# A change to a kernel

A Trainium2 kernel in raw Bass. Each change is traced through the code before it is run; then its result is given, and at the end why.

## The inputs

From the reference program:

~~~python
D_MODEL = 1024
BATCH = 1
SEQ = 512
DEPTH = 1
DEC_BATCH = 8
DEC_SEQ = 8
PAST_LEN = 256
PAGE_SIZE = 128
N_HEADS = 8
N_KV = 2
GROUP = N_HEADS // N_KV
HEAD_DIM = 64
ATTN_W = N_HEADS * HEAD_DIM
KV_W = N_KV * HEAD_DIM
CMP_LEN = 32
CMP_STRIDE = 16
SEL_LEN = 64
N_SEL = 8
WINDOW = 512
Q_BLOCK = 128
FORCE_BONUS = 1000.0
CONV_CH = D_MODEL // 2
CONV_WIDTH = 31
D_FF = 2816
FFN_CONV_WIDTH = 3
IN_W = ATTN_W + 6 * KV_W + 3 * N_HEADS + 2 * CONV_CH + 2 * D_MODEL
EPS = 1e-6
NEG = -1e30
TINY = 1e-30
kernel_name = "nsa_conformer_gated_hybrid_step"
~~~

The reference program's inputs, by name, type and shape:

~~~text
x_prompt: float32 [1, 512, 1024]
x_sample: float32 [8, 8, 1024]
cache_kv: float32 [1, 20, 128, 4, 2, 64]
state_kv_win: float32 [1, 8, 256, 2, 2, 64]
state_conv: float32 [1, 8, 30, 512]
state_ffn: float32 [1, 8, 2, 5632]
page_table: int32 [8, 2]
norm_mix_pre: float32 [1, 1024]
norm_mix_post: float32 [1, 1024]
norm_ffn_pre: float32 [1, 1024]
norm_ffn_post: float32 [1, 1024]
w_in: float32 [1, 1024, 4376]
w_phi_k: float32 [1, 2048, 64]
b_phi_k: float32 [1, 64]
w_phi_v: float32 [1, 2048, 64]
b_phi_v: float32 [1, 64]
w_attn_out: float32 [1, 512, 1024]
conv_w: float32 [1, 31, 512]
conv_b: float32 [1, 512]
conv_ln_g: float32 [1, 512]
conv_ln_b: float32 [1, 512]
w_conv_out: float32 [1, 512, 1024]
w_out: float32 [1, 1024, 1024]
w_up: float32 [1, 1024, 5632]
ffn_conv_w: float32 [1, 3, 5632]
ffn_conv_b: float32 [1, 5632]
w_down: float32 [1, 2816, 1024]
~~~

## The kernel

This version passes the check below. Parts that the changes do not touch are left out, as marked.

~~~python
from contextlib import ExitStack
import concourse.bass as bass
from concourse import mybir
F32 = mybir.dt.float32
F32R = mybir.dt.float32r
BF16 = mybir.dt.bfloat16
I32 = mybir.dt.int32
ALU = mybir.AluOpType
ACT = mybir.ActivationFunctionType
AX = mybir.AxisListType
P = 128
D = 1024
KT = D // P
SEQ = 512
DB, DT = 8, 8
NS = DB * DT
NT = SEQ + NS
TT = 5
HALF = NT // 2
PAST = 256
PAGE = 128
NPG = DB * PAST // PAGE
HEADS, KVH, G, HD = 8, 2, 4, 64
CL, CS = 32, 16
NCP = (SEQ - CL) // CS + 1
NCS = (PAST + DT - CL) // CS + 1
CC_T = SEQ + DB * PAST
NCALL = (CC_T - CL) // CS + 1
CH = 512
CT = CH // P
CW = 31
HIST = CW - 1
SB_S = HIST + DT
EXT = HIST + SEQ + DB * SB_S
FF = 2816
FT = FF // P
FW = 3
UEXT = 2 + SEQ + DB * (2 + DT)
CEXT = UEXT - 2
EPS = 1e-6
NEG = -1e30
TINY = 1e-30
OFF_KV = 512
OFF_GATE = OFF_KV + 6 * 128
OFF_GLU = OFF_GATE + 24
OFF_MRG = OFF_GLU + 2 * CH
IN_W = OFF_MRG + 2 * D
ROWS = [P] * 4 + [NS]
P_FW = 0
P_CW = P_FW + FW * 2 * FT
P_FB = P_CW + CW * CT
P_CB = P_FB + 2 * FT
P_GPRE = P_CB + CT
P_GFFN = P_GPRE + KT
P_LNG = P_GFFN + KT
P_LNB = P_LNG + CT
P_ALL = P_LNB + CT
S_GLU = 0
S_KV = S_GLU + 2 * CT
S_Q = S_KV + 6
S_GATE = S_Q + 4
S_G1 = S_GATE + 1
S_G0 = S_G1 + KT
S_MRG = S_G0 + KT
S_OUT = S_MRG + KT
S_UP = S_OUT + KT
S_DOWN = S_UP + 2 * FT
S_END = S_DOWN + FT
KV_SLOT = (2, 3, 0, 4, 1, 5)
S_CMP_K = S_KV + 1
S_CST = S_KV + 4
S_TOK = S_Q
S_GTOK = S_G1 + 1
S_GSEL = S_G1 + 3
S_VC = S_G1 + 5
LN_MEAN, LN_XC, LN_SQ, LN_VAR, LN_TAKE = (13, 29), (14, 30), (15, 31), (45, 47), (46, 48)
SEQ_GROUPS = [(0, 3), (3, 3), (6, 2)]
AHEAD = 1
def slot_dmas(s):
    if S_Q <= s < S_GATE:
        return 2
    if S_MRG <= s < S_OUT:
        return 3
    return 1
def raw_value(s):
    return 16 * sum(slot_dmas(x) for x in range(s % 2, s + 1, 2))
UNITS = [(4 + hf, 0, g, c) for hf in range(2) for c in (0, 1, 2) for g in range(KVH)]
UNITS += [(i, r, g, c) for i in (3, 2, 1, 0) for r in range(G) for c in (1, 2) for g in range(KVH)]
NU = len(UNITS)
NPAIR = NU // 2
LAST = [max(n for n, u in enumerate(UNITS) if u[0] == q) for q in range(6)]
LN_ADD = (4, 6, 8, 36, 38, 40)
LN_ROOT, LN_NORM, LN_SWISH = NU, NU, NU + 6
FIRST = [min(n for n, u in enumerate(UNITS) if u[0] == q) for q in range(6)]
def taps_by(s, s0):
    done = sum(3 if t < S_G1 else 2 for t in range(s0, s))
    return CW * done // (3 * (S_G1 - s0) + 2 * KT)
def place(q):
    return 5 - q if q < 4 else q - 4
FILL = [(2, 2)] * 6 + [(1, 1)] * 16 + [(2, 1), (2, 1), (2, 0)] * 2 + [(2, 2)] * 10 + [(4, 4), (2, 2), (2, 2)]
def fill_at(p, place):
    x = sum(a + b for a, b in FILL[:p])
    return (x, x + FILL[p][0]) if place == 0 else (x + FILL[p][0], x + sum(FILL[p]))
FILL_END = [min(p for p in range(len(FILL)) if fill_at(p, 1)[1] >= 8 * (j + 1)) for j in range(2 * KT)]
assert sum(a + b for a, b in FILL) == 16 * KT and len(FILL) == NPAIR + 3
assert all(fill_at(p, 1)[1] == 8 * (j + 1) for j, p in enumerate(FILL_END))
def width(n):
    q, _, _, c = UNITS[n]
    return (q + 1) * P if q < 4 else (DB * NCS if c == 0 else PAST + NS)
def build_layer(nc, x_prompt, x_sample, cache_kv, state_kv_win, state_conv, state_ffn, page_table,
# ... lines 111 to 116 left out
    with ctx:
        base = (nc.sbuf_base + 63) // 32 * 32
        def at(name, shape, dt, col):
            return nc.alloc_sbuf_tensor_at(name, shape, dt, offset=base + 4 * col)
        A = 0
        B = A + 2 * KT * NT
        C = B + 6 * 1024
        DD = C + 4 * NT
        E = DD + 6 * NT
        FV = E + TT * 768
        GK = FV + NPG * P
        H = GK + 2 * DB * PAST
        I = H + NPG * P
        J = I + 4096 + 2 * CC_T + 2 * 768
        K = J + CT * EXT + CT * NT + 8
# ... lines 132 to 138 left out
        qT = at("qT", [P, G, NT], F32, C)
# ... lines 140 to 161 left out
        sc = at("sc", [P, HEADS, NCP], F32, I + 9728)
# ... lines 163 to 201 left out
        used = [K]
        def small(name, shape, dt=F32):
            cols = 1
            for d in shape[1:]:
                cols *= d
            if dt == BF16:
                cols = (cols + 1) // 2
            t = at(name, shape, dt, used[0])
            used[0] += (cols + 7) // 8 * 8
            return t
# ... lines 212 to 218 left out
        rsel = small("rsel", [P, G])
        cneg = small("cneg", [P, 4, NCP])
        c01 = small("c01", [P, 4, NCP])
        mean_w = small("mean_w", [P, P])
        par = small("par", [P, P_ALL])
        bphi = small("bphi", [P, 2])
        ss = small("ss", [P, TT])
        ssh = small("ssh", [P, 2, TT])
        rstd = small("rstd", [P, TT])
        nmax = small("nmax", [P, NU])
        esum = small("esum", [P, NU])
        rinv = small("rinv", [P, NU])
        gtok = small("gtok", [P, TT, 24])
        gsel4 = small("gsel4", [P, 2, 6, G])
        gsel = small("gsel", [P, 2, 6])
        kcmp = small("kcmp", [P, NCP + DB * NCS])
        vcmpT = small("vcmpT", [P, NCP + DB * NCS])
        vcp = small("vcp", [NCP, P])
        vcs = small("vcs", [DB * NCS, P])
        qs = small("qs", [P, 2, P])
        cmax = small("cmax", [P, HEADS])
        csum = small("csum", [P, HEADS])
        cgate = small("cgate", [P, HEADS])
        ptab = small("ptab", [1, NPG], I32)
        pT3 = at("pT3", [P, 512], F32, used[0])
        sfT = small("sfT", [P, 2 * FT, 2 * DB])
        pT_at = [pT[:, 0, :], pT[:, 1, :], pT[:, 2, :], pT3[:, :]]
        assert base + 4 * used[0] <= nc.sbuf_usable_end, (base + 4 * used[0], nc.sbuf_usable_end)
        ps = ctx.enter_context(nc.psum_tensor("ps", [P, 8, 512], F32))
        pf = ps[:, :, :].rearrange("p b n -> p (b n)")
        LO = 512 - HALF
        def pair(q, a=0, b=NT, m=P):
            return pf[0:m, 1024 * q + LO + a:1024 * q + LO + b]
        def sem(name):
            return ctx.enter_context(nc.semaphore(name))
        raw_in = [sem("raw_in0"), sem("raw_in1")]
        hi_done = sem("hi_done")
        lo_done = sem("lo_done")
        slot_used = sem("slot_used")
        par_in = sem("par_in")
        scv_in = sem("scv_in")
        x_in = [sem(f"x_in{i}") for i in range(TT)]
        ptab_in = sem("ptab_in")
        bphi_in = sem("bphi_in")
        page_in = [sem("page_in0"), sem("page_in1")]
        phi_in = sem("phi_in")
        pool_init = sem("pool_init")
        const_ok = sem("const_ok")
        par_t = sem("par_t")
        par_ok = sem("par_ok")
# ... lines 269 to 288 left out
        kv_ok = sem("kv_ok")
        cc_ok = sem("cc_ok")
        q_ok = sem("q_ok")
        gt_ok = sem("gt_ok")
        mid_t = sem("mid_t")
        gtok_ok = sem("gtok_ok")
        g1_ok = sem("g1_ok")
        g0_full = sem("g0_full")
        g0_ev = sem("g0_ev")
        ktok_t = sem("ktok_t")
        ktok_ok = sem("ktok_ok")
        cst_t = sem("cst_t")
        cst_ok = sem("cst_ok")
        cst_out = sem("cst_out")
        kv_out = sem("kv_out")
        win_out = sem("win_out")
        cmp_mm = sem("cmp_mm")
        cmp_ok = sem("cmp_ok")
        vc_t = sem("vc_t")
        vc_ok = sem("vc_ok")
        rsel_ok = sem("rsel_ok")
        gsel_mm = sem("gsel_mm")
        gsel_ok = sem("gsel_ok")
        qs_ok = sem("qs_ok")
        s_full = sem("s_full")
        nmax_ok = sem("nmax_ok")
        exp_ok = sem("exp_ok")
        rinv_ok = sem("rinv_ok")
        scaled = sem("scaled")
        pt_full = sem("pt_full")
        pt_part = sem("pt_part")
        pt_ok = sem("pt_ok")
        pt_odd = sem("pt_odd")
        pt_half = sem("pt_half")
        pv_done = sem("pv_done")
        cs_half = sem("cs_half")
        cs_full = sem("cs_full")
        cs_step = sem("cs_step")
        ce_in = sem("ce_in")
        ce_ok = sem("ce_ok")
        pc_ok = sem("pc_ok")
        pct_full = sem("pct_full")
        pct_ok = sem("pct_ok")
        oh_ok = sem("oh_ok")
        ol_ok = sem("ol_ok")
        ln_mean = sem("ln_mean")
        ln_sum = sem("ln_sum")
        ln_xc = sem("ln_xc")
        ln_sq = sem("ln_sq")
        ln_var = sem("ln_var")
        ln_step = sem("ln_step")
        ln_rs = sem("ln_rs")
        ln_xn = sem("ln_xn")
        silu_ok = sem("silu_ok")
# ... lines 343 to 409 left out
        def out_w(st):
            if st < 2:
                b = (S_OUT + st) % 2
                return wh[:, b, :], wl[:, b, :]
            if st < 4:
                return wo1[:, st - 2, 0, :], wo1[:, st - 2, 1, :]
            if st < 6:
                return wo2[:, st - 4, 0, :], wo2[:, st - 4, 1, :]
            return wo3[:, st - 6, :], wo3[:, 2, :] if st == 6 else wo4[:, :]
        def out_ps(i):
            q = 1024 * (i if i < 4 else 2)
            return pf[0:ROWS[i], q:q + D]
        def z2_ps(i):
            q = 1024 * (0, 1, 3, 1, 3)[i]
            return pf[:, q:q + KT * ROWS[i]].rearrange("p (k t) -> p k t", t=ROWS[i])
        def z2_piece(n):
            i, a, b, h, c0 = ((0, 0, P, 0, 0), (1, 0, P, 0, P), (2, 0, 32, 0, 2 * P), (2, 32, P, 1, 0),
                              (3, 0, P, 1, 96), (4, 0, NS, 1, 96 + P))[n]
            return i, z2_ps(i)[:, :, a:b], z2[:, h, 0, :, c0:c0 + b - a], z2[:, h, 1, :, c0:c0 + b - a]
        def tap(c, l, part):
            w = par[:, P_CW + l * CT + c:P_CW + l * CT + c + 1]
            if part == 0:
                return w, ext[:, c, l:l + SEQ], yc[:, c, 0:SEQ]
            return (w, ext[:, c, HIST + SEQ:EXT].rearrange("p (b t) -> p b t", t=SB_S)[:, :, l:l + DT],
                    yc[:, c, SEQ:NT].rearrange("p (b t) -> p b t", t=DT))
# ... lines 435 to 440 left out
            def ring_free(s):
                sp.wait_ge(hi_done, s - 1)
                sp.wait_ge(lo_done, s - 1)
            def col_tile(s, v, c0, n=P):
                if s >= 2:
                    ring_free(s)
                dst = rawk[:, s % 2] if n == P else raw[:, s % 2, 0:KT * n].rearrange("p (k n) -> p k n", n=n)
                sp.dma_start(dst, v[:, :, c0:c0 + n]).then_inc(raw_in[s % 2], 16)
# ... lines 449 to 497 left out
        def _(pool):
            pool.sem_inc(h_mul, AHEAD)
            pool.dma_start(ptab[:, :], page_table.rearrange("b j -> (b j)").unsqueeze(0)).then_inc(ptab_in, 16)
            init = [0]
            def fill(t, v):
                pool.wait_ge(pool_init, init[0])
                nc.gpsimd.memset(t, v).then_inc(pool_init, 1)
                init[0] += 1
            def select(t, op, fillv, b0, pattern, cm):
                pool.wait_ge(pool_init, init[0])
                nc.gpsimd.affine_select(out=t, in_=t, compare_op=op, fill=fillv, base=b0, pattern=pattern,
                                        channel_multiplier=cm).then_inc(pool_init, 1)
                init[0] += 1
            fill(ident[:, :], 0.0)
            select(ident[:, :], ALU.not_equal, 1.0, 0, [[-1, P]], 1)
            pool.wait_ge(pool_init, init[0])
            nc.gpsimd.tensor_copy(identb[:, :], ident[:, :]).then_inc(const_ok, 1)
            pool.wait_ge(ptab_in, 16)
            def load_page(n):
                if n >= 2:
                    pool.wait_ge(past_t, n - 1)
                    pool.wait_ge(vcopy, 2 * (n - 1))
                pg = pool.value_load(ptab[0:1, n:n + 1], min_val=0, max_val=cache_kv.shape[1] - 1)
                pool.dma_start(page[:, n % 2, 0:512], cache_v[bass.ds(pg, 1)].rearrange("a t n -> (a t) n"))\
                    .then_inc(page_in[n % 2], 16)
                pool.dma_start(page[:, n % 2, 512:768], swin_v[n]).then_inc(page_in[n % 2], 16)
            load_page(0)
            load_page(1)
            fill(causal[:, :], 0.0)
            select(causal[:, :], ALU.is_ge, NEG, 0, [[-1, P]], 1)
            fill(rowsel[:, :, :], 1.0)
            for g in range(KVH):
                select(rowsel[g * HD:(g + 1) * HD, :, :].rearrange("k h p -> k (h p)"), ALU.is_equal, 0.0, 0,
                       [[-DT, DB], [0, G], [-1, DT]], 1)
            fill(newmask[:, :], 0.0)
            for g in range(KVH):
                rows = slice(g * HD, (g + 1) * HD)
                select(newmask[rows, :], ALU.is_ge, NEG, 0, [[-1, NS]], 1)
                select(newmask[rows, :], ALU.is_ge, NEG, DT - 1, [[DT, DB], [0, DT]], -1)
            fill(cmpmask[:, :], 0.0)
            for g in range(KVH):
                rows = slice(g * HD, (g + 1) * HD)
                select(cmpmask[rows, :], ALU.is_ge, NEG, 0, [[-DT, DB], [0, NCS]], 1)
                select(cmpmask[rows, :], ALU.is_ge, NEG, DT - 1, [[DT, DB], [0, NCS]], -1)
            fill(rselT[:, :], 1.0)
            select(rselT[:, :], ALU.is_equal, 0.0, 0, [[0, 4], [-1, G], [0, DT]], 1)
            fill(cneg[:, :, :], 0.0)
            select(cneg[:, :, :], ALU.is_ge, NEG, 1 - CL, [[P, 4], [-CS, NCP]], 1)
            fill(c01[:, :, :], 1.0)
            select(c01[:, :, :], ALU.is_ge, 0.0, 1 - CL, [[P, 4], [-CS, NCP]], 1)
            fill(phi[:, :, :], 0.0)
            pool.wait_ge(pool_init, init[0])
            nc.gpsimd.memset(mean_w[:, :], 1.0 / CH).then_inc(const_ok, 1)
            def load_phi(w):
                for g in range(KVH):
                    pool.dma_start(phi[g * HD:(g + 1) * HD, :, g * HD:(g + 1) * HD],
                                   w[0].rearrange("(l h) e -> h l e", h=HD)).then_inc(phi_in, 16)
            load_phi(w_phi_k)
            for g in range(KVH):
                for q, b in enumerate((b_phi_k, b_phi_v)):
                    pool.dma_start(bphi[g * HD:(g + 1) * HD, q:q + 1], b[0].unsqueeze(1)).then_inc(bphi_in, 16)
            for n in range(NPG):
                pool.wait_ge(page_in[n % 2], 32 * (n // 2 + 1))
                nc.gpsimd.tensor_copy(vsel[:, n, :], page[:, n % 2, 384:512]).then_inc(vcopy, 1)
                nc.gpsimd.tensor_copy(vwin[:, n, :], page[:, n % 2, 640:768]).then_inc(vcopy, 1)
                if n + 2 < NPG:
                    load_page(n + 2)
            pool.dma_start(wins_v[:, 0:PAST, :], state_kv_win[0].rearrange("b t a g h -> b t (a g h)"))\
                .then_inc(win_out, 16)
            for j in range(2):
# ... lines 568 to 572 left out
            for l in range(1, CW):
                pool.wait_ge(conv_prod, 2 * (l + 1))
                if l > 1:
                    pool.wait_ge(conv_3, l - 1)
                nc.gpsimd.tensor_tensor(yc[:, CT - 1, :], yc[:, CT - 1, :], cprod[:, l % 3, :], ALU.add)\
                    .then_inc(conv_3, 1)
            pool.wait_ge(gsel_ok, 1)
            for n, (q, r, g, c) in enumerate(UNITS):
# ... lines 581 to 585 left out
                if n in LN_ADD:
# ... lines 587 to 597 left out
                    nc.gpsimd.tensor_tensor(lnv[:, :], src[:, 0, :] if j % 3 == 0 else lnv[:, :], src[:, j % 3 + 1, :],
                                            ALU.add).then_inc(ln_sum, 1)
            pool.wait_ge(c_step, 2 * CT)
            pool.wait_ge(m_attn, 1)
# ... lines 602 to 636 left out
        def _(act):
# ... lines 638 to 648 left out
            def hi(s):
                act.wait_ge(raw_in[s % 2], raw_value(s))
                if s >= 2:
                    act.wait_ge(slot_used, s - 1)
                n = KT * 24 if s == S_GATE else 1024
                nc.scalar.copy(wh[:, s % 2, 0:n], raw[:, s % 2, 0:n]).then_inc(hi_done, 1)
            for t in range(TT + 1):
                if t < TT:
# ... lines 657 to 667 left out
            hi(0)
            hi(1)
            act.wait_ge(par_ok, 2)
            act.wait_ge(sq_done, TT)
            for k in range(KT):
                act.wait_ge(z_full, k + 1)
                nc.scalar.activation(zh[:, k, :], pf[:, 1024 * (k % 4):1024 * (k % 4) + NT], ACT.Copy,
                                     scale=par[:, P_GPRE + k:P_GPRE + k + 1]).then_inc(zhi_ok, 1)
            def cmp_bias(j):
                dst = (kcmp, vcmpT)[j]
                act.wait_ge(cmp_mm, j + 1)
                bk = 4
                nc.scalar.activation(dst[:, 0:NCP], ps[:, bk, 0:NCP], ACT.Identity, bias=bphi[:, j:j + 1])\
                    .then_inc(cmp_ok, 1)
                nc.scalar.activation(
                    dst[:, NCP:].rearrange("p (b n) -> p b n", n=NCS),
                    ps[:, bk, SEQ // CS:SEQ // CS + DB * PAST // CS].rearrange("p (b n) -> p b n", b=DB)[:, :, 0:NCS],
                    ACT.Identity, bias=bphi[:, j:j + 1]).then_inc(cmp_ok, 1)
            def state_rows_out():
                act.wait_ge(vcopy, 2 * NPG)
                act.wait_ge(cst_t, 1)
                nc.scalar.copy(cst[96:96 + HIST, 2, :], ps[0:HIST, 5, :]).then_inc(cst_ok, 1)
                for q, (_, nb) in enumerate(SEQ_GROUPS):
                    act.wait_ge(cst_t, q + 2)
                    nc.scalar.copy(cst[0:nb * SB_S, q, :], ps[0:nb * SB_S, (6, 7, 4)[q], :]).then_inc(cst_ok, 1)
                act.wait_ge(cst_ok, 4)
                act.dma_start(conv_prompt[0, 0], cst[96:96 + HIST, 2, :]).then_inc(cst_out, 16)
                for b in range(DB):
                    r0 = (b % 3) * SB_S + DT
                    act.dma_start(conv_sample[0, b], cst[r0:r0 + HIST, b // 3, :]).then_inc(cst_out, 16)
            def kv_rows(i):
                act.wait_ge(ktok_t, i + 1)
                b0 = (6 if i < 4 else 4) * 512
                nc.scalar.copy(ktok[0:ROWS[i], i, :], pf[0:ROWS[i], b0:b0 + 768]).then_inc(ktok_ok, 1)
            def kv_rows_out(i):
                act.wait_ge(ktok_ok, i + 1)
                act.dma_start(kvp_v[i * P:(i + 1) * P, :], ktok[:, i, 0:512]).then_inc(kv_out, 16)
                act.dma_start(winp_v[i * P:(i + 1) * P, :], ktok[:, i, 512:768]).then_inc(kv_out, 16)
# ... lines 706 to 722 left out
            def cmp_exp(i):
                act.wait_ge(ce_in, i + 1)
                if i >= 1:
                    act.wait_ge(pc_ok, i)
                nc.scalar.activation(se[:, :, :], sc[:, :, :], ACT.Exp).then_inc(ce_ok, 1)
            for s in range(S_G0):
                act.wait_ge(slot_used, s + 1)
# ... lines 730 to 737 left out
                elif s < S_Q:
                    nc.scalar.copy(kvT[:, KV_SLOT[s - S_KV], :], pair(e % 2)).then_inc(kv_ok, 1)
                elif s < S_GATE:
                    nc.scalar.mul(qT[:, s - S_Q, :], pair(e % 2), HD ** -0.5).then_inc(q_ok, 1)
                elif s == S_GATE:
                    nc.scalar.activation(gT[:, :], pair(e % 2, m=24), ACT.Sigmoid).then_inc(gt_ok, 1)
# ... lines 744 to 762 left out
                if s == S_GATE:
                    act.wait_ge(q_ok, G)
                    nc.scalar.copy(qs[:, :, :].rearrange("p h (b r t) -> p (h b) r t", r=G, t=DT),
                                   qT[:, :, SEQ:NT].rearrange("p r (b t) -> p b r t", t=DT)).then_inc(qs_ok, 1)
                if s == S_GTOK:
                    act.wait_ge(mid_t, 1)
                    nc.scalar.copy(gtok[:, 0:4, :], ps[:, 5, 0:96].rearrange("p (i c) -> p i c", c=24))\
                        .then_inc(gtok_ok, 1)
                    nc.scalar.copy(gtok[0:NS, 4, :], ps[0:NS, 5, 96:120]).then_inc(gtok_ok, 1)
                if s == S_VC:
                    act.wait_ge(vc_t, 1)
                    nc.scalar.copy(vcp[:, :], ps[0:NCP, 6, 256:256 + P]).then_inc(vc_ok, 1)
                    nc.scalar.copy(vcs[:, :], ps[0:DB * NCS, 6, 384:384 + P]).then_inc(vc_ok, 1)
            def gate_out(j):
                t = j // 2
# ... lines 778 to 785 left out
                else:
                    act.wait_ge(pv_done, LAST[5] + 1)
                nc.scalar.copy(g0_at[t][:, (j % 2) * HALF:(j % 2 + 1) * HALF], ps[:, 3, 0:HALF]).then_inc(g0_ev, 1)
            act.wait_ge(cst_out, 16 * (1 + DB))
            act.wait_ge(conv_3, CW - 1)
            for n in range(NU + 7):
                if n < NU:
# ... lines 793 to 795 left out
                    nc.scalar.activation(probs_at[n % 4][:, 0:width(n)], ps[:, n % 3, 0:width(n)], ACT.Exp,
                                         bias=nmax[:, n:n + 1], accum_out=esum[:, n:n + 1]).then_inc(exp_ok, 1)
                m = n - 4
                if 0 <= m < NU and m % 2:
# ... lines 800 to 803 left out
                    if q < 4:
                        nc.scalar.copy(pT_at[m % 4][:, 0:width(m)], ps[:, 4 + m % 2, 0:width(m)]).then_inc(pt_odd, 1)
                    elif c == 0:
                        nc.scalar.copy(pT_at[m % 4][0:DB * NCS, 0:P], ps[0:DB * NCS, 4 + m % 2, 0:P])\
                            .then_inc(pt_odd, 1)
                    else:
                        nc.scalar.copy(pT_at[m % 4][:, 0:PAST], ps[:, 4 + m % 2, 0:PAST]).then_inc(pt_half, 1)
                        nc.scalar.copy(pT_at[m % 4][0:NS, PAST:PAST + P], ps[0:NS, 4 + m % 2, PAST:PAST + P])\
                            .then_inc(pt_odd, 1)
# ... lines 813 to 855 left out
            def gate_0(m):
                if m >= 2:
                    act.wait_ge(m_sum, m - 1)
                nc.scalar.activation(ms[:, m % 2, 0, :], g0_at[m], ACT.Sigmoid).then_inc(m_sig, 1)
# ... lines 860 to 866 left out
            for st in range(2, 8):
                s = S_OUT + st
                act.wait_ge(raw_in[s % 2], raw_value(s))
                act.wait_ge(slot_used, S_MRG)
                nc.scalar.copy(out_w(st)[0], raw[:, s % 2, :]).then_inc(hi_done, 1)
            def square(i, half, s_end, junk_i, done):
                if half == 1 and i < TT - 1:
                    act.wait_ge(o_tile if s_end == S_UP else d_tile, i + 1)
                else:
                    act.wait_ge(slot_used, s_end)
                m = ROWS[i]
                nc.scalar.activation(junk_i[0:m], ps[0:m, (half * TT + i) % 8, :], ACT.Square,
                                     accum_out=ssh[0:m, half, i:i + 1]).then_inc(done, 1)
            def square_out(i):
                act.wait_ge(o_tile, i + 1)
                m = ROWS[i]
                nc.scalar.activation(hb[0:m, i, :], out_ps(i), ACT.Square, accum_out=ss[0:m, i:i + 1]).then_inc(o_sq, 1)
            def root_out(i):
                act.wait_ge(rs2_step, 2 * i + 2)
                m = ROWS[i]
                nc.scalar.activation(rstd[0:m, i:i + 1], ss[0:m, i:i + 1], ACT.Sqrt).then_inc(rs2, 1)
            def square_x1(i):
                act.wait_ge(x1_ok, i + 1)
                m = ROWS[i]
                nc.scalar.activation(hb[0:m, i, :], x1[0:m, i, :], ACT.Square,
                                     accum_out=ss[0:m, i:i + 1]).then_inc(sq3, 1)
            def root_x1(i):
                act.wait_ge(rs3_step, 2 * i + 2)
                m = ROWS[i]
                nc.scalar.activation(rstd[0:m, i:i + 1], ss[0:m, i:i + 1], ACT.Sqrt).then_inc(rs3, 1)
            def z2_high(n):
                i, src, high, _ = z2_piece(n)
                act.wait_ge(z2_full, i + 1)
                if n < 3:
                    act.wait_ge(slot_used, S_OUT + 4)
                else:
                    act.wait_ge(o_tile, TT)
                if n == 3:
                    act.wait_ge(z2_ok, 3)
                nc.scalar.copy(high, src).then_inc(z2_hi, 1)
            for t in range(6):
                if t < 3:
# ... lines 909 to 931 left out
            with act.Fori(0, FT) as i:
                for j in range(2):
                    b = (S_UP + j) % 2
                    act.wait_ge(raw_in[b], 16 * i + raw_value(S_UP + j + 2))
                    act.wait_ge(slot_used, 2 * i + (S_UP + j + 1))
                    nc.scalar.copy(wh[:, b, :], raw[:, b, :]).then_inc(hi_done, 1)
                    act.wait_ge(cv_step, 6 * i + AHEAD)
                    nc.scalar.copy(u[:, j, 2:2 + SEQ], pair(j, 0, SEQ)).then_inc(u_ev[j], 1)
                    nc.scalar.copy(u[:, j, 2 + SEQ:UEXT].rearrange("p (b t) -> p b t", t=DT + 2)[:, :, 2:DT + 2],
                                   pair(j, SEQ, NT).rearrange("p (b t) -> p b t", t=DT)).then_inc(u_ev[j], 1)
                act.wait_ge(cv_step, 6 * i + 3 + AHEAD)
                nc.scalar.activation(cv[:, 0, :], cv[:, 0, :], ACT.Gelu_apprx_tanh).then_inc(act_ok, 1)
            for kc in range(FT // 2):
                hi(S_DOWN + kc + 2)
                for q in range(2 * kc, min(2 * kc + 2, 11)):
                    act.wait_ge(ul_t, q + 1)
                    nc.scalar.copy(ustage[:, q * 512:(q + 1) * 512], ps[0:18, 5 + q % 3, :]).then_inc(ul_ev, 1)
            act.wait_ge(ffn_out, 32)
            act.wait_ge(gp2_in, 16)
            def root4(i):
                act.wait_ge(rs4_step, 2 * i + 2)
                m = ROWS[i]
                nc.scalar.activation(rstd[0:m, i:i + 1], ss[0:m, i:i + 1], ACT.Sqrt).then_inc(rs4, 1)
# ... lines 955 to 966 left out
        def _(dve):
            def lo(s):
                dve.wait_ge(hi_done, s + 1)
                n = KT * 24 if s == S_GATE else 1024
                nc.vector.tensor_tensor(wl[:, s % 2, 0:n], raw[:, s % 2, 0:n], wh[:, s % 2, 0:n].bitcast(F32),
                                        ALU.subtract).then_inc(lo_done, 1)
# ... lines 973 to 1005 left out
            def past(n):
                dve.wait_ge(past_t, n + 1)
                bk = 4 + n % 4
                a0 = (SEQ + n * P) // CS
                for j in range(2):
                    nc.vector.tensor_copy(cc[:, j, :, a0:a0 + P // CS],
                                          ps[:, bk, j * P:(j + 1) * P].rearrange("p (a s) -> p s a", s=CS))\
                        .then_inc(past_ev, 1)
                nc.vector.tensor_copy(kpast[:, :, n * P:(n + 1) * P],
                                      ps[:, bk, 256:512].rearrange("p (j t) -> p j t", j=2)).then_inc(past_ev, 1)
            def conv_taps(done, tiles, l0, l1):
                for l in range(l0, l1):
                    for part in range(2):
                        for n, c in enumerate(tiles):
                            w, src, dst = tap(c, l, part)
                            if l == 0:
                                if part == 0 and n == 0:
                                    dve.wait_ge(hist_ok, 2 * CT)
                                    dve.wait_ge(ext0, 1)
                                    dve.wait_ge(glu_p, tiles[-1] + 1)
                                    dve.wait_ge(glu_ok, tiles[-1] + 1)
                                nc.vector.tensor_scalar(dst, src, w, par[:, P_CB + c:P_CB + c + 1], ALU.mult,
                                                        ALU.add).then_inc(done, 1)
                            else:
                                dve.wait_ge(done, (2 * (l - 1) + part) * len(tiles) + n + 1)
                                nc.vector.scalar_tensor_tensor(dst, src, w, dst, ALU.mult, ALU.add)\
                                    .then_inc(done, 1)
            cstep = [0]
            def link(ins):
                cstep[0] += 1
                ins.then_inc(cs_step, 1)
                dve.wait_ge(cs_step, cstep[0])
            def cmp_soft(i):
                dve.wait_ge(cs_full, i + 1)
                link(nc.vector.tensor_tensor(
                    sc[:, :, :], ps[:, 7, 0:HEADS * 32].rearrange("p (h n) -> p h n", n=32)[:, :, 0:NCP],
                    cneg[:, 3 - i, :].unsqueeze(1).broadcast_to([P, HEADS, NCP]), ALU.add))
                link(nc.vector.tensor_reduce(cmax[:, :], sc[:, :, :], AX.X, ALU.max))
                nc.vector.tensor_tensor(sc[:, :, :], sc[:, :, :],
                                        cmax[:, :].unsqueeze(2).broadcast_to([P, HEADS, NCP]),
                                        ALU.subtract).then_inc(ce_in, 1)
            def cmp_norm(i):
                dve.wait_ge(ce_ok, i + 1)
                if i >= 1:
                    dve.wait_ge(pct_full, 2 * i)
                link(nc.vector.tensor_tensor(se[:, :, :], se[:, :, :],
                                             c01[:, 3 - i, :].unsqueeze(1).broadcast_to([P, HEADS, NCP]), ALU.mult))
                link(nc.vector.tensor_reduce(csum[:, :], se[:, :, :], AX.X, ALU.add))
                link(nc.vector.tensor_scalar(csum[:, :], csum[:, :], TINY, None, ALU.max))
                link(nc.vector.reciprocal(csum[:, :], csum[:, :]))
                link(nc.vector.tensor_tensor(cgate[:, :], csum[:, :], gtok[:, 3 - i, 0:HEADS], ALU.mult))
                nc.vector.tensor_tensor(sm[:, :, :], se[:, :, :],
                                        cgate[:, :].unsqueeze(2).broadcast_to([P, HEADS, NCP]),
                                        ALU.mult).then_inc(pc_ok, 1)
            def cmp_turn(i, hf):
                dve.wait_ge(pct_full, 2 * i + hf + 1)
                if i >= 2:
                    dve.wait_ge(pv_done, LAST[3 - (i - 2)] + 1)
                nc.vector.tensor_copy(pcT[:, i % 2, 4 * hf:4 * hf + 4, :].rearrange("p h t -> p (h t)"),
                                      ps[0:NCP, 7, :]).then_inc(pct_ok, 1)
            for s in range(S_G0):
                if s < S_G0 - 1:
# ... lines 1068 to 1087 left out
                if s == S_GSEL:
# ... lines 1089 to 1091 left out
                    for hf in range(2):
                        nc.vector.tensor_tensor(
                            gsel4[:, hf], ps[:, 5, 128 + 32 * hf:128 + 32 * hf + 24].rearrange("p (c r) -> p c r", r=G),
                            rsel[:, :].unsqueeze(1).broadcast_to([P, 6, G]), ALU.mult).then_inc(rsel_ok, 1)
                    dve.wait_ge(rsel_ok, 3)
                    nc.vector.tensor_reduce(gsel[:, :, :].rearrange("p h c -> p (h c)"),
# ... lines 1098 to 1203 left out
            def gained(i, half, sq, out, gain, done):
                dve.wait_ge(sq, half * TT + i + 1)
                m = ROWS[i]
                cols = slice(half * 512, (half + 1) * 512)
                nc.vector.tensor_tensor(out[0:m, i, cols], ps[0:m, (half * TT + i) % 8, :], gain[0:m, cols],
                                        ALU.mult).then_inc(done, 1)
            def first_half(sq, pre):
                dve.wait_ge(sq, TT)
                nc.vector.tensor_scalar(ssh[:, 0, 0:4], ssh[:, 0, 0:4], 1.0 / D, EPS, ALU.mult, ALU.add)\
                    .then_inc(pre, 1)
                nc.vector.tensor_scalar(ssh[0:NS, 0, 4:5], ssh[0:NS, 0, 4:5], 1.0 / D, EPS, ALU.mult, ALU.add)\
                    .then_inc(pre, 1)
            def mean_square(i, sq, pre, step):
                m = ROWS[i]
                dve.wait_ge(sq, TT + i + 1)
                dve.wait_ge(pre, 2)
                nc.vector.scalar_tensor_tensor(ss[0:m, i:i + 1], ssh[0:m, 1, i:i + 1], 1.0 / D, ssh[0:m, 0, i:i + 1],
                                               ALU.mult, ALU.add).then_inc(step, 1)
                dve.wait_ge(step, 2 * i + 1)
                nc.vector.reciprocal(ss[0:m, i:i + 1], ss[0:m, i:i + 1]).then_inc(step, 1)
            def add_normed(i, src, rs, ev, ok):
                m = ROWS[i]
                dve.wait_ge(rs, i + 1)
                dve.wait_ge(ev, TT + i + 1)
                nc.vector.scalar_tensor_tensor(x1[0:m, i, :], src[0:m, i, :], rstd[0:m, i:i + 1], x1[0:m, i, :],
                                               ALU.mult, ALU.add).then_inc(ok, 1)
            def scaled_out(i):
                dve.wait_ge(o_sq, i + 1)
                m = ROWS[i]
                nc.vector.tensor_scalar(ss[0:m, i:i + 1], ss[0:m, i:i + 1], 1.0 / D, EPS, ALU.mult, ALU.add)\
                    .then_inc(rs2_step, 1)
                dve.wait_ge(rs2_step, 2 * i + 1)
                nc.vector.reciprocal(ss[0:m, i:i + 1], ss[0:m, i:i + 1]).then_inc(rs2_step, 1)
                nc.vector.tensor_tensor(hb[0:m, i, :], out_ps(i), gpost[0:m, :], ALU.mult).then_inc(o_ev, 1)
            def add_out(i):
                dve.wait_ge(rs2, i + 1)
                dve.wait_ge(o_ev, i + 1)
                m = ROWS[i]
                nc.vector.scalar_tensor_tensor(x1[0:m, i, :], hb[0:m, i, :], rstd[0:m, i:i + 1], x1[0:m, i, :],
                                               ALU.mult, ALU.add).then_inc(x1_ok, 1)
            def mean_x1(i):
                dve.wait_ge(sq3, i + 1)
                m = ROWS[i]
                nc.vector.tensor_scalar(ss[0:m, i:i + 1], ss[0:m, i:i + 1], 1.0 / D, EPS, ALU.mult, ALU.add)\
                    .then_inc(rs3_step, 1)
                dve.wait_ge(rs3_step, 2 * i + 1)
                nc.vector.reciprocal(ss[0:m, i:i + 1], ss[0:m, i:i + 1]).then_inc(rs3_step, 1)
            def norm_x1(i):
                dve.wait_ge(rs3, i + 1)
                m = ROWS[i]
                nc.vector.scalar_tensor_tensor(hb[0:m, i, :], x1[0:m, i, :], rstd[0:m, i:i + 1], gffn[0:m, :],
                                               ALU.mult, ALU.mult).then_inc(xn2, 1)
            def z2_low(n):
                _, src, high, low = z2_piece(n)
                dve.wait_ge(z2_hi, n + 1)
                nc.vector.tensor_tensor(low, src, high.bitcast(F32), ALU.subtract).then_inc(z2_ok, 1)
# ... lines 1260 to 1291 left out
            with dve.Fori(0, FT) as i:
                for j in range(2):
# ... lines 1294 to 1312 left out
                    nc.vector.tensor_scalar(cv[:, j, :], u[:, j, 0:CEXT], par[:, bass.ds(t + P_FW, 1)],
                                            par[:, bass.ds(t + P_FB, 1)], ALU.mult, ALU.add).then_inc(cv_step, 1)
                    for l in (1, 2):
                        dve.wait_ge(cv_step, 6 * i + 3 * j + l + AHEAD)
                        nc.vector.scalar_tensor_tensor(cv[:, j, :], u[:, j, l:l + CEXT],
                                                       par[:, bass.ds(t + P_FW + l * 2 * FT, 1)],
                                                       cv[:, j, :], ALU.mult, ALU.add).then_inc(cv_step, 1)
                dve.wait_ge(h_mul, 2 * i + 2 + AHEAD)
                nc.vector.tensor_scalar(hh[:, bass.ds(i, 1), :], hs[:, :].unsqueeze(1), 1.0, None, ALU.mult)\
# ... lines 1322 to 1341 left out
        def _(pe):
            def three(out, a, b, start, stop):
                (ah, al), (bh, bl) = a, b
                nc.tensor.matmul(out, ah, bh, start=start, stop=False)
                nc.tensor.matmul(out, ah, bl, start=False, stop=False)
                return nc.tensor.matmul(out, al, bh, start=False, stop=stop)
            def tile(q, slot, k0, kn, src, m=P, view=None, halves=(0, 1)):
# ... lines 1349 to 1360 left out
                return last
            pe.wait_ge(const_ok, 1)
            pe.wait_ge(par_in, 16 * 9)
            nc.tensor.transpose(ps[:, 6, 0:P], par_raw[:, 0, :], ident[:, :])
# ... lines 1365 to 1367 left out
            def turn_x(src, full, taken):
                for k in range(KT):
                    if k == 3:
                        pe.wait_ge(par_ok, 2)
                    if k >= 4:
                        pe.wait_ge(taken, k - 3)
                    for i in range(TT):
                        c0 = 1024 * (k % 4) + i * P
                        mm = nc.tensor.transpose(pf[:, c0:c0 + ROWS[i]], src[0:ROWS[i], i, k * P:(k + 1) * P],
                                                 ident[0:ROWS[i], 0:ROWS[i]])
                    mm.then_inc(full, 1)
                pe.wait_ge(taken, KT)
# ... lines 1380 to 1387 left out
            def past(n):
                pe.wait_ge(page_in[n % 2], 32 * (n // 2 + 1))
                if n == 0:
                    pe.wait_ge(hist_ok, 2 * CT)
                    pe.wait_ge(par_ok, 2)
                if n >= 4:
                    pe.wait_ge(past_ev, 3 * (n - 3))
                for j, c0 in enumerate((0, 128, 256, 512)):
                    mm = nc.tensor.transpose(ps[:, 4 + n % 4, j * P:(j + 1) * P], page[:, n % 2, c0:c0 + P],
                                             ident[:, :])
                mm.then_inc(past_t, 1)
# ... lines 1399 to 1411 left out
            def state_rows():
                for c in range(CT):
                    mm = nc.tensor.transpose(ps[0:HIST, 5, c * P:(c + 1) * P], ext[:, c, SEQ:SEQ + HIST], ident[:, :])
                mm.then_inc(cst_t, 1)
                for q, (b0, nb) in enumerate(SEQ_GROUPS):
                    if q == 2:
                        pe.wait_ge(cmp_ok, 2)
                    for c in range(CT):
                        c0 = HIST + SEQ + b0 * SB_S
                        mm = nc.tensor.transpose(ps[0:nb * SB_S, (6, 7, 4)[q], c * P:(c + 1) * P],
                                                 ext[:, c, c0:c0 + nb * SB_S], ident[:, :])
                    mm.then_inc(cst_t, 1)
            def kv_rows(i):
                if i == 0:
                    pe.wait_ge(kv_ok, 6)
                    pe.wait_ge(cst_ok, 4)
                elif i < 4:
                    pe.wait_ge(ktok_ok, i)
                else:
                    pe.wait_ge(cmp_ok, 4)
                for j in range(6):
                    c0 = (6 if i < 4 else 4) * 512 + j * P
                    mm = nc.tensor.transpose(pf[0:ROWS[i], c0:c0 + P], kvT[:, KV_SLOT[j], i * P:i * P + ROWS[i]], ident[:, :])
                mm.then_inc(ktok_t, 1)
            def cmp_scores(i):
                q0 = (3 - i) * P
                if i == 0:
                    pe.wait_ge(cmp_ok, 4)
                else:
                    pe.wait_ge(pct_ok, 2 * i)
                if i in (1, 2):
                    pe.wait_ge(ln_xc, CT * i)
                if i == 3:
                    pe.wait_ge(ln_step, 2)
                for h in range(HEADS):
                    g, r = h // G, h % G
                    if h == G:
                        pe.wait_ge(cs_half, i + 1)
                    mm = nc.tensor.matmul(ps[:, 7, h * 32:h * 32 + NCP], qT[g * HD:(g + 1) * HD, r, q0:q0 + P],
                                          kcmp[g * HD:(g + 1) * HD, 0:NCP], start=True, stop=True)
                    if h == G - 1:
                        mm.then_inc(cs_half, 1)
                mm.then_inc(cs_full, 1)
            z = (zh, zl)
            for s in range(S_G0):
                pe.wait_ge(lo_done, s + 1)
                if s >= 2:
                    t = s - 2
                    if t < S_KV and t % 2 == 0:
                        pe.wait_ge(sg_ok, t // 2 + 1)
                    elif t < S_KV:
                        pe.wait_ge(glu_p, t // 2 + 1)
                        pe.wait_ge(glu_ok, t // 2 + 1)
                    elif t < S_Q:
                        pe.wait_ge(kv_ok, t - S_KV + 1)
                    elif t < S_GATE:
                        pe.wait_ge(q_ok, t - S_Q + 1)
                    elif t == S_GATE:
                        pe.wait_ge(gt_ok, 1)
                    else:
# ... lines 1472 to 1498 left out
                if s == S_GSEL:
                    pe.wait_ge(const_ok, 2)
                    pe.wait_ge(gtok_ok, 2)
                    nc.tensor.transpose(ps[:, 5, 256:256 + G], rselT[:, :], ident[0:G, 0:G])
# ... lines 1503 to 1506 left out
                if s == S_VC:
                    pe.wait_ge(cmp_ok, 4)
                    nc.tensor.transpose(ps[0:NCP, 6, 256:256 + P], vcmpT[:, 0:NCP], ident[:, :])
                    nc.tensor.transpose(ps[0:DB * NCS, 6, 384:384 + P], vcmpT[:, NCP:], ident[:, :]).then_inc(vc_t, 1)
            def gate(x0, x1):
                for x in range(x0, x1):
# ... lines 1513 to 1523 left out
            def cmp_turn(i, hf):
                if hf == 0:
                    pe.wait_ge(pc_ok, i + 1)
                else:
                    pe.wait_ge(pct_ok, 2 * i + 1)
                for h in range(4):
                    mm = nc.tensor.transpose(ps[0:NCP, 7, h * P:(h + 1) * P], sm[:, 4 * hf + h, :], ident[:, :])
                mm.then_inc(pct_full, 1)
            def scores(p):
# ... lines 1533 to 1550 left out
                if c == 0:
                    for rows, bk in heads:
                        nc.tensor.matmul(ps[:, bk, 0:w], qs[rows, hf, :], kcmp[rows, NCP:], start=True, stop=False)
                    for rows, bk in heads:
                        nc.tensor.matmul(ps[:, bk, 0:w], rowsel[rows, hf, :], cmpmask[rows, :], start=False,
                                         stop=True).then_inc(s_full, 1)
                    return
                for b in range(4):
# ... lines 1559 to 1671 left out
            def attn_out(m):
                s = S_MRG + m
                pe.wait_ge(lo_done, s + 1)
                if m >= 2:
                    pe.wait_ge(m_mul, 2 * m - 2)
                tile(2 * (m % 2), s % 2, 0, CT, (oh, ol)).then_inc(m_attn, 1)
            def conv_out(m):
                s = S_MRG + m
                tile(2 * (m % 2) + 1, s % 2, CT, CT, (ch, cl_at)).then_inc(slot_used, 1)
# ... lines 1681 to 1711 left out
            pe.wait_ge(m_mul, 2 * KT - 2)
            def out_mm(i, kc, half, used=False):
                w = [v.rearrange("p (k n) -> p k n", n=512) for v in out_w(2 * kc + half)]
                for kk in range(2):
                    k = 2 * kc + kk
                    mm = three(out_ps(i)[:, half * 512:(half + 1) * 512],
                               (mh[:, k, i * P:i * P + ROWS[i]], ml[:, k, i * P:i * P + ROWS[i]]),
                               (w[0][:, kk, :], w[1][:, kk, :]), k == 0, k == KT - 1)
                    if used:
                        mm.then_inc(slot_used, 1)
                return mm
            def turn_z2(i):
                pe.wait_ge(xn2, i + 1)
                for k in range(KT):
                    mm = nc.tensor.transpose(z2_ps(i)[:, k, :], hb[0:ROWS[i], i, k * P:(k + 1) * P],
                                             ident[0:ROWS[i], 0:ROWS[i]])
                mm.then_inc(z2_full, 1)
# ... lines 1729 to 1777 left out
            def last_rows(half, kc):
                if half or kc > 5:
                    return
                pe.wait_ge(u_kept, 4 * FT)
                for q in range(2 * kc, min(2 * kc + 2, 11)):
                    if q >= 3:
                        pe.wait_ge(ul_ev, q - 2)
                    for t in range(4):
                        mm = nc.tensor.transpose(ps[0:18, 5 + q % 3, t * P:(t + 1) * P], ulast[:, 4 * q + t, :],
                                                 ident[:, :])
                    mm.then_inc(ul_t, 1)
# ... lines 1789 to 1791 left out
_INS = ["x_prompt", "x_sample", "cache_kv", "state_kv_win", "state_conv", "state_ffn", "page_table",
# ... lines 1793 to 1795 left out
_OUTS = [(1, SEQ, D), (DB, DT, D), (1, 1, SEQ, 4, KVH, HD), (1, DB, DT, 4, KVH, HD), (1, 1, SEQ, 2, KVH, HD),
         (1, DB, PAST + DT, 2, KVH, HD), (1, 1, HIST, CH), (1, DB, HIST, CH), (1, 1, FW - 1, 2 * FF),
         (1, DB, FW - 1, 2 * FF)]
def kernel(**inputs):
# ... lines 1800 to 1805 left out
    for name in _INS:
        a = _np.ascontiguousarray(inputs[name])
        arrays[f"in_{name}_dram"] = a
        args.append(nc.dram_tensor(f"in_{name}_dram", a.shape, _mybir.dt.from_np(a.dtype), kind="ExternalInput").ap())
    for i, shape in enumerate(_OUTS):
        args.append(nc.dram_tensor(f"out_{i}_dram", shape, _mybir.dt.float32, kind="ExternalOutput").ap())
# ... lines 1812 to 1815 left out
~~~

## The check

Each version is built for the chip and then run in the instruction-level simulator with its race detector on. The run must end, and the outputs must be finite and agree with the reference within bounds. A version can fail by a data race, a semaphore race, a deadlock, NaN or inf, wrong values, a read of memory that it has not written, or a refusal by the build. The simulator fills memory that was never written with NaN and refuses most reads of bytes that still belong to an earlier tile.

## Change 1, to the kernel above

~~~diff
--- before.py
+++ after.py
@@ -241,6 +241,7 @@
         cgate = small("cgate", [P, HEADS])
         ptab = small("ptab", [1, NPG], I32)
         pT3 = at("pT3", [P, 512], F32, used[0])
+        kblk = at("kblk", [P, KVH, 32], F32, used[0])
         sfT = small("sfT", [P, 2 * FT, 2 * DB])
         pT_at = [pT[:, 0, :], pT[:, 1, :], pT[:, 2, :], pT3[:, :]]
         assert base + 4 * used[0] <= nc.sbuf_usable_end, (base + 4 * used[0], nc.sbuf_usable_end)
@@ -304,6 +305,7 @@
         win_out = sem("win_out")
         cmp_mm = sem("cmp_mm")
         cmp_ok = sem("cmp_ok")
+        kblk_ok = sem("kblk_ok")
         vc_t = sem("vc_t")
         vc_ok = sem("vc_ok")
         rsel_ok = sem("rsel_ok")
@@ -321,7 +323,6 @@
         pt_odd = sem("pt_odd")
         pt_half = sem("pt_half")
         pv_done = sem("pv_done")
-        cs_half = sem("cs_half")
         cs_full = sem("cs_full")
         cs_step = sem("cs_step")
         ce_in = sem("ce_in")
@@ -546,6 +547,7 @@
             fill(c01[:, :, :], 1.0)
             select(c01[:, :, :], ALU.is_ge, 0.0, 1 - CL, [[P, 4], [-CS, NCP]], 1)
             fill(phi[:, :, :], 0.0)
+            fill(kblk[:, :, :], 0.0)
             pool.wait_ge(pool_init, init[0])
             nc.gpsimd.memset(mean_w[:, :], 1.0 / CH).then_inc(const_ok, 1)
             def load_phi(w):
@@ -683,6 +685,12 @@
                     dst[:, NCP:].rearrange("p (b n) -> p b n", n=NCS),
                     ps[:, bk, SEQ // CS:SEQ // CS + DB * PAST // CS].rearrange("p (b n) -> p b n", b=DB)[:, :, 0:NCS],
                     ACT.Identity, bias=bphi[:, j:j + 1]).then_inc(cmp_ok, 1)
+                if j == 0:
+                    act.wait_ge(const_ok, 2)
+                    for g in range(KVH):
+                        rows = slice(g * HD, (g + 1) * HD)
+                        nc.scalar.activation(kblk[rows, g, 0:NCP], ps[rows, 4, 0:NCP], ACT.Identity,
+                                             bias=bphi[rows, 0:1]).then_inc(kblk_ok, 1)
             def state_rows_out():
                 act.wait_ge(vcopy, 2 * NPG)
                 act.wait_ge(cst_t, 1)
@@ -1038,8 +1046,9 @@
             def cmp_soft(i):
                 dve.wait_ge(cs_full, i + 1)
                 link(nc.vector.tensor_tensor(
-                    sc[:, :, :], ps[:, 7, 0:HEADS * 32].rearrange("p (h n) -> p h n", n=32)[:, :, 0:NCP],
-                    cneg[:, 3 - i, :].unsqueeze(1).broadcast_to([P, HEADS, NCP]), ALU.add))
+                    sc[:, :, :].rearrange("p (g r) n -> p g r n", g=KVH),
+                    ps[:, 7, 0:HEADS * 32].rearrange("p (r g n) -> p g r n", r=G, n=32)[:, :, :, 0:NCP],
+                    cneg[:, 3 - i, :].unsqueeze(1).unsqueeze(1).broadcast_to([P, KVH, G, NCP]), ALU.add))
                 link(nc.vector.tensor_reduce(cmax[:, :], sc[:, :, :], AX.X, ALU.max))
                 nc.vector.tensor_tensor(sc[:, :, :], sc[:, :, :],
                                         cmax[:, :].unsqueeze(2).broadcast_to([P, HEADS, NCP]),
@@ -1443,14 +1452,10 @@
                     pe.wait_ge(ln_xc, CT * i)
                 if i == 3:
                     pe.wait_ge(ln_step, 2)
-                for h in range(HEADS):
-                    g, r = h // G, h % G
-                    if h == G:
-                        pe.wait_ge(cs_half, i + 1)
-                    mm = nc.tensor.matmul(ps[:, 7, h * 32:h * 32 + NCP], qT[g * HD:(g + 1) * HD, r, q0:q0 + P],
-                                          kcmp[g * HD:(g + 1) * HD, 0:NCP], start=True, stop=True)
-                    if h == G - 1:
-                        mm.then_inc(cs_half, 1)
+                pe.wait_ge(kblk_ok, 2)
+                for r in range(G):
+                    mm = nc.tensor.matmul(ps[:, 7, r * 64:(r + 1) * 64], qT[:, r, q0:q0 + P],
+                                          kblk[:, :, :].rearrange("p g n -> p (g n)"), start=True, stop=True)
                 mm.then_inc(cs_full, 1)
             z = (zh, zl)
             for s in range(S_G0):
~~~

### Trace

1. The diff, hunk by hunk:
 - `kblk = at("kblk", [P, KVH, 32], F32, used[0])`: 64 fp32 columns at the column where `pT3` (512 columns) and `sfT` also begin.
 - semaphore `kblk_ok` added, `cs_half` removed.
 - Pool: `fill(kblk[:, :, :], 0.0)` before the second `const_ok` increment.
 - ACT, in `cmp_bias(0)`: a wait on `const_ok` 2, then two activations from PSUM bank 4 into `kblk`, each incrementing `kblk_ok`.
 - DVE, `cmp_soft`: 4-D views of bank 7, `sc` and `cneg`.
 - PE, `cmp_scores`: eight K=64 matmuls on `kcmp` with a `cs_half` wait become four K=128 matmuls on `kblk` after `kblk_ok` 2.

2. Is the arithmetic right? For r, the output is columns r*64..r*64+63 of bank 7, the sum over 128 partitions of `qT[:, r, ...]` times `kblk`. Rows 0-63 of `kblk` hold keys in block g=0 and rows 64-127 in block g=1, the rest zero. So column r*64+g*32+n is the score of head (g, r). The DVE view `"p (r g n) -> p g r n"` reads address r*64+g*32+n, and `sc` splits h as g*G+r, as `h // G, h % G` did. For g=1, r=2: column 160..190, `sc` head 6. Correct. Column 31 of each block is zero and is not read. This closes.

3. Operands: stationary `qT[:, r, q0:q0+P]` is 128x128 and moving `kblk` is 128x64, both F32. The output is 64 fp32 columns in one bank. The DVE operation has partition plus three free dimensions and one PSUM input. ACT reads rows 64-127 of PSUM and writes the same rows of `kblk`. Pool writes SBUF only. Nothing illegal shows. Each matmul starts and stops on its own columns, so clearing the bank's bits loses no partial sum.

4. The removed `cs_half`: its wait was in `cmp_scores` at h == G and its increment at h == G - 1, both deleted. It separated matmuls on different row tiles (rows 0-63 and 64-127) writing bank 7. The new matmuls all span 128 rows, so that hazard is gone. No printed wait on it remains.

5. Could the new ACT wait hang? `const_ok` gets its first increment after `identb`, and its second on the `mean_w` memset, whose own wait is for `pool_init`; further ahead in Pool's queue stands the wait for `ptab_in`. Pool then goes to `load_phi(w_phi_k)`. The compression matmul needs `phi`, so by `cmp_mm` 1 the fills have normally been done. No cycle appears. The wait also orders ACT's writes of `kblk` after Pool's zero fill: the memset waits `pool_init` at `init[0]`, which counts that fill. Closed by `pool.wait_ge(pool_init, init[0])`. The PE wait `kblk_ok` 2 equals the two increments, and both come from one queue.

6. PSUM bank 4 in `cmp_bias(0)`. The order on ACT is:
 - wait `cmp_mm` 1;
 - `kcmp` first part, `cmp_ok` 1;
 - `kcmp` second part, `cmp_ok` 2;
 - new: `kblk[rows, g, 0:NCP]` from `ps[rows, 4, 0:NCP]`, twice, `kblk_ok` 1 and 2.
 Who overwrites bank 4 next, and on which wait? In `state_rows` on PE: `if q == 2: pe.wait_ge(cmp_ok, 2)`, then for q == 2 transposes into `ps[0:nb * SB_S, (6, 7, 4)[q], ...]`, which is bank 4, partitions 0..75 (nb = 2, SB_S = 38), columns 0..511. That wait is met once the two old activations have finished. The new reads come after the second increment, on partitions 0-63 and 64-127, columns 0..30. They overlap the transposes' columns and rows.

7. Does something else order the PE write behind the new reads? The only semaphore raised by the new reads is `kblk_ok`, and its only wait is in `cmp_scores`. That comes later: for i = 0 it waits `cmp_ok` 4, which needs `cmp_bias(1)`. A later ACT increment (a `kv_ok` or `q_ok` issued after `cmp_bias(0)`) could order it if PE waited for one before `state_rows`. The call sites are in left-out lines. The printed guard itself protects bank 4 only up to `cmp_ok` 2. The j = 1 compression matmul also lands in bank 4 (`bk = 4` for both j), and must similarly be released by the evacuation of j = 0. Its wait is not printed, but the count that means "j = 0 evacuated" is 2. Unless a later increment intervenes for both, PE writes and ACT reads of one bank and quadrant are unordered. The Trainium skill's PSUM page says two engines on the same bank and quadrant collide, raise an error, and colliding reads return wrong data.

8. SBUF life of `kblk`. It shares its first 64 columns with `pT3`, which is `pT_at[3]`. ACT writes it for every m with m % 4 == 3. m = 3 is unit (4, 0, 1, 1), q = 4 and c = 1, so `nc.scalar.copy(pT_at[m % 4][:, 0:PAST], ...)` at n = 7 writes all 128 partitions, columns 0..255. This replaces all of `kblk`.

9. Are all reads of `kblk` done by n = 7? `cmp_scores(1)` waits `ln_xc` 4, `cmp_scores(2)` waits `ln_xc` 8, and `cmp_scores(3)` waits `ln_step` 2. `LN_XC` is (14, 30) and `LN_VAR` starts at 45. `LN_ADD` is compared with n in the unit loop, and these numbers follow it. So the reads for i = 1, 2, 3 come after about n = 14, 30 and 45, and `kblk` is written only once, in `cmp_bias(0)`. Those three calls multiply queries by attention weights. On a chip `sc`, `sm` and the compressed output of three query tiles would become wrong but finite; in the check the simulator would refuse the read of `kblk`, whose bytes then belong to `pT3`.

10. Is that overlap also unordered? For m = 4k+3 ACT copies into `pT3` after the PE transposes of m, and PE waits for the copy only before the product that uses it. A `cmp_scores` issued between the two reads `kblk` with no order against the copy; a call issued elsewhere is ordered, but after the first copy it still reads overwritten data. The exact place is left out, so this race is possible, while the wrong data is certain.

11. `sfT` overlap and space: `sfT` takes 44*16 = 704 columns from the same base, so `kblk` adds no bytes. Since `pT3` already destroys those columns, `sfT` must be filled later than the attention. No new early conflict comes from it.

12. Weighing. The data in `kblk` is wrong for certain, as `pT3` overwrites it before three of its four uses. Met earlier, and reported while running, is the conflict on bank 4: the new ACT reads follow the increment that releases the bank to PE. A second possible race lies on `pT3` against `kblk`. The race detector should speak before the outputs are compared. A data race is the forecast, with a refused read of `kblk` as the alternative if hidden waits order both places.

Verdict before the run: it fails with a data race (chance of passing: 2 in 100).

### Result

The version failed with a data race.

~~~text
PsumBankConflict: PSUM bank conflict (core 0): PE WRITE(ps) and the earlier Activation READ(ps) both use PSUM bank 4, partitions 0-31, and nothing orders them: the earlier instruction is Activation instruction #52 and engine PE is only synchronized with Activation instructions through #51.
Prior Instruction I-1290 : ACT Activation wait:S[const_ok]>=2 out=[dt.float32@kblk_155_set:[[64, 64], [1, 31]]] in=[dt.float32@ps_set+2048:[[4096, 64], [1, 31]], dt.float32@bphi_135_set:[[2, 64], [1, 1]], 1, 0] func=ActivationFunctionType.Identity  update:S[kblk_ok]++1
Current Instruction I-4772 :  PE Matmult wait:S[cmp_ok]>=2 out=[dt.float32@ps_set+2048:[[4096, 76], [1, 128]]] in=[dt.float32@ident_123_set:[[128, 128], [1, 128]], dt.float32@ext_81_set+770:[[3384, 128], [1, 76]]] start_tensor_calc=True stop_tensor_calc=True is_transpose=True tile_size=(128, 128) tile_position=(0, 0) 
~~~

## Trying a fix

Steps 6 and 7 found it: Activation #52, I-1290, reads bank 4 for `kblk`; PE's transpose I-4772 waits only `cmp_ok` 2, hence through #51. The release must follow those reads. Steps 8 and 9 found the second fault, `pT3` over `kblk`; the base moves past it.

~~~diff
--- before.py
+++ after.py
@@ -242,5 +242,5 @@
         ptab = small("ptab", [1, NPG], I32)
         pT3 = at("pT3", [P, 512], F32, used[0])
-        kblk = at("kblk", [P, KVH, 32], F32, used[0])
+        kblk = at("kblk", [P, KVH, 32], F32, used[0] + 512)
         sfT = small("sfT", [P, 2 * FT, 2 * DB])
         pT_at = [pT[:, 0, :], pT[:, 1, :], pT[:, 2, :], pT3[:, :]]
@@ -680,4 +680,10 @@
                 act.wait_ge(cmp_mm, j + 1)
                 bk = 4
+                if j == 0:
+                    act.wait_ge(const_ok, 2)
+                    for g in range(KVH):
+                        rows = slice(g * HD, (g + 1) * HD)
+                        nc.scalar.activation(kblk[rows, g, 0:NCP], ps[rows, 4, 0:NCP], ACT.Identity,
+                                             bias=bphi[rows, 0:1]).then_inc(kblk_ok, 1)
                 nc.scalar.activation(dst[:, 0:NCP], ps[:, bk, 0:NCP], ACT.Identity, bias=bphi[:, j:j + 1])\
                     .then_inc(cmp_ok, 1)
@@ -686,10 +692,4 @@
                     ps[:, bk, SEQ // CS:SEQ // CS + DB * PAST // CS].rearrange("p (b n) -> p b n", b=DB)[:, :, 0:NCS],
                     ACT.Identity, bias=bphi[:, j:j + 1]).then_inc(cmp_ok, 1)
-                if j == 0:
-                    act.wait_ge(const_ok, 2)
-                    for g in range(KVH):
-                        rows = slice(g * HD, (g + 1) * HD)
-                        nc.scalar.activation(kblk[rows, g, 0:NCP], ps[rows, 4, 0:NCP], ACT.Identity,
-                                             bias=bphi[rows, 0:1]).then_inc(kblk_ok, 1)
             def state_rows_out():
                 act.wait_ge(vcopy, 2 * NPG)
~~~

With both `kblk` reads ahead of the two `cmp_ok` increments, count 2 covers them; no count changes, and Pool's second `const_ok` increment does not depend on `cmp_ok`. `kblk` now takes columns 512 to 575, past the 512 of `pT3` and inside the 704 of `sfT`, so the space total stays. The main risk is a left-out line that fills the tail of `sfT` before the last `cmp_scores`; a fill after attention is likely. Chance of passing: 77 in 100.

The patched version passed the check.

The run confirms that `cmp_ok` 2, now raised after both `kblk` reads, orders bank 4; the patched version was not run on a chip. The patch cures the fault. In exchange, `cmp_ok` now follows the `const_ok` wait and both reads. PE could instead wait for `kblk_ok` 2 in `state_rows`. No run tested the move of `kblk` alone, and the late fill of `sfT` is a guess at left-out lines.

## Why change 1 failed

The rule is in the Trainium skill's PSUM page: on a chip, overlapping accesses raise `PSUM_COLLISION`, and a colliding read mostly returns wrong data. Before the change the last ACT read of bank 4 for j = 0 itself carried the increment that PE waits for. The `const_ok` wait before the added reads could only widen the window. Whether the accesses overlap on a given run depends on timing.

The trace in hindsight. Steps 6 and 7 decided it. The result settles the doubt in step 7 for `state_rows`: no later ACT increment reaches PE before that transpose. Whether the j = 1 compression matmul was also unordered is not shown; its wait is left out.

Steps 6 and 8 hold on a recount: bank 4 rows 0 to 75, m = 3 copied at n = 7 into columns 0 to 255. Step 11 counts the 704 columns of `sfT` rightly, but `pT3` covers only the first 512 of them. Its argument for a late fill therefore does not reach columns 512 to 575, where the patch puts `kblk`.

The second fault, `pT3` over `kblk` in steps 8 to 10, was not reached by a run. Its timing rests on `LN_XC` and `LN_VAR`, whose use lies in left-out lines, so "certain" in steps 10 and 12 is stronger than the printed code supports. The patched version does not have that overlap: `kblk` sits at `used[0] + 512`, beyond `pT3`, still inside the columns of `sfT`.

To carry over. When a change adds a read of a PSUM bank after the reads that were there, check that a wait ahead of the next writer of the bank on another engine counts an increment that shows the new read complete, such as one on that read or on a later compute instruction of its engine, not one on a trailing nop. A buffer placed at a shared column needs its last read compared with the first write of each neighbour there.
